# A change to a kernel

A Trainium2 kernel in Tile. Each change is traced through the code before it is run; then its result is given, and at the end why.

## The inputs

From the reference program:

~~~python
D_MODEL = 1024
BATCH = 1
SEQ = 256
DEPTH = 2
N_MIXERS = 2
N_NSA_LAYERS = (DEPTH + N_MIXERS - 1) // N_MIXERS
N_SSD_LAYERS = DEPTH // N_MIXERS
NSA_HEADS = 16
NSA_HEAD_DIM = 64
NSA_KV_GROUPS = 4
NSA_HEADS_PER_GROUP = NSA_HEADS // NSA_KV_GROUPS
COMP_BLOCK = 32
COMP_STRIDE = 16
COMP_HIDDEN = 256
SEL_BLOCK = 64
N_SELECT = 16
N_LOCAL_BLOCKS = 2
WINDOW = 512
N_BRANCHES = 3
WIN_Q_BLOCK = 128
SEL_Q_BLOCK = 16
NSA_Q_DIM = NSA_HEADS * NSA_HEAD_DIM
NSA_KV_DIM = NSA_KV_GROUPS * NSA_HEAD_DIM
NSA_PROJ_DIM = NSA_Q_DIM + 2 * N_BRANCHES * NSA_KV_DIM + NSA_HEADS * N_BRANCHES
SSD_EXPAND = 2
SSD_D_INNER = SSD_EXPAND * D_MODEL
SSD_HEAD_DIM = 64
SSD_HEADS = SSD_D_INNER // SSD_HEAD_DIM
SSD_GROUPS = 4
SSD_STATE = 128
SSD_CONV = 4
SSD_CHUNK = 128
SSD_CONV_DIM = SSD_D_INNER + 2 * SSD_GROUPS * SSD_STATE
SSD_PROJ_DIM = SSD_D_INNER + SSD_CONV_DIM + SSD_HEADS
FFN_HIDDEN = 2816
FFN_CONV = 3
RMS_EPS = 1e-6
NEG_INF = -1e30
SEL_FORCE = 1e9
DEPTH_2 = 1
CHUNK = 64
def setup_inputs(seed=0):
    out = dict(first_inputs(seed))
    for name, value in second_inputs(seed + 1).items():
        if name != "x":
            out[name + "_2"] = value
    return out
def setup_inputs(seed=0):
    import zlib
    import numpy as np
    out = dict(_drawn_inputs(seed))
    spreads = {}
    factors = {'ssd_conv_b': 2.93,
     'ssd_d': 3.053,
     'mem_norm_2': 35.19,
     'norm_pre_mix_2': 3.568,
     'norm_post_mix_2': 6.568,
     'norm_pre_ffn_2': 14.532,
     'norm_post_ffn_2': 91.483,
     'gdn_out_norm_2': 75.183}
    for name, (base, spread) in spreads.items():
        noise = np.random.default_rng([zlib.crc32(name.encode()), seed]).standard_normal(out[name].shape)
        drawn = base * np.exp(spread * noise) if base else spread * noise
        out[name] = __import__('jax').numpy.asarray(drawn.astype(out[name].dtype))
    for name, factor in factors.items():
        out[name] = (out[name] * factor).astype(out[name].dtype)
    return out
~~~

## The kernel

This version passes the check below. Parts that the changes do not touch are left out, as marked.

~~~python
from collections import deque
from contextlib import ExitStack, contextmanager
import numpy as np
import concourse.bass as bass
import concourse.bacc as bacc
import concourse.tile as tile
from concourse import mybir
F32 = mybir.dt.float32
F32R = mybir.dt.float32r
BF16 = mybir.dt.bfloat16
AF = mybir.ActivationFunctionType
ALU = mybir.AluOpType
AX = mybir.AxisListType
PSUM = bass.MemoryType.PSUM
P = 128
S = 256
D = 1024
KT = D // P
FFN = 2816
NPAIR = FFN // P
# ... lines 21 to 26 stand in the diff
STAGES = ("nsa", "ffn0", "ssd", "ffn1", "gdn", "ffn2")
# ... lines 28 to 33 stand in the diff
BF = (1.7, 1.8, 2.5, 0.0, 1.5, 1.2, 1.5, 1.3, 1.2, 1.5, 2.5, 1.5, 1.5, 2.5, 1.5, 1.5, 1.5, 1.5)
GF = (5.0, 5.3, 2.2, 0.0, 1.3, 0.0, 3.8, 0.0, 0.0, 5.2, 5.7, 2.6, 1.3, 0.0, 0.6, 0.0, 0.0, 0.8, 0.0, 2.5, 0.0, 0.0, 5.3, 0.9, 2.0, 0.3, 0.0, 9.0, 15.1, 28.2, 3.0, 6.1, 0.0, 0.0, 1.3, 0.2, 2.3, 0.9, 1.8, 0.0, 0.5, 0.9, 0.0, 1.3, 0.7, 1.3, 0.0, 0.0, 0.0, 4.0, 2.1, 1.2, 1.3, 0.0, 1.0, 0.0, 0.3, 1.2, 0.0, 0.0, 2.1, 9.5, 0.0, 19.3)
W_POOL = ()
W_AHEAD = 62
TAP = 9
TAPG = 0
LEAD_N = 108
# ... lines 41 to 49 left out
POOL_E = 1
# ... lines 51 to 57 left out
    cols, at = [], 0
# ... lines 59 to 70 left out
    same = (i[:, None] // 64 == i[None, :] // 64).astype(np.float32)
# ... lines 72 to 97 left out
PARAM_COLS = {}
DBG = None
def _pack_params(inp):
    cols, at = [], 0
# ... lines 102 to 113 left out
    def rows(v):
# ... lines 115 to 197 left out
class X:
    def __init__(self):
        self.hi, self.lo = [], []
        self.r = self.rb = self.tail = None
class Net:
# ... lines 203 to 206 left out
        self.cp = pool("cp", 1)
        self.wp = pool("wp", W_BUFS)
        self.xp = pool("xp", 1)
        self.np_ = pool("np", 2)
# ... lines 211 to 216 left out
        self.hold = ()
        self.rest = False
        self.pool_lo = 0
        self.lead = 0
        self.before_pool = None
        self.last = self.squared = ()
        self.stage = 0
        self.paces = deque()
    def tail(self, what, n):
        full = [self.cp.tile([P, KT * 48], dt, tag=f"tail{i}", name=self.nm("tail")) for i, dt in enumerate((F32, F32R, F32R))]
        raw, hi, lo = [v[:, :KT * n].rearrange("p (k n) -> p k n", k=KT) for v in full]
        self.nc.sync.dma_start(full[0][:, :KT * n], self.ap[what])
        return raw, hi, lo, full[0]
    def nm(self, s):
        self.n += 1
        return f"{s}_{self.n}"
    def bank(self, kind="b"):
        if kind == "acc":
            return self.pa.tile([P, 512], F32, tag="acc", name=self.nm("acc"))
        return self.pb.tile([P, 512], F32, tag=kind, name=self.nm(kind))
# ... lines 237 to 239 left out
    def pc(self, name, i=0, n=1):
        o, first = PARAM_COLS[name] + i, PARAM_COLS["rest"]
        return self.par0[:, o:o + n] if o < first else self.par[:, o - first:o - first + n]
    def mm(self, out, lhsT, rhs, start=True, stop=True):
        n = 1
        for v in rhs.shape[1:]:
            n *= v
        m = 1
        for v in lhsT.shape[1:]:
            m *= v
        one = max(m, n) / 2400 + 0.002 if lhsT.dtype != F32 else 2 * max(m * 2, n * 2) / 2400 + 0.004
        self.pe += one
        self.nc.tensor.matmul(out, lhsT, rhs, start=start, stop=stop, skip_group_check=True)
    def tr(self, out, in_):
        self.pe += 0.107
        n = in_.shape[0]
        self.nc.tensor.transpose(out, in_, self.c("ident", n)[:, :n])
    def add(self, label, gen):
        self.q.append((label, gen))
    def fill(self, us):
        goal = self.pe + us
        while self.q and self.pe < goal:
            self._step()
# ... lines 263 to 274 left out
        before, self.lead = self.lead, lead
# ... lines 276 to 278 left out
    def run(self, gen):
        for _ in gen:
            pass
# ... lines 282 to 288 left out
    def split(self, src, hi, lo, lo_engine=None):
        self.nc.scalar.activation(hi, src, AF.Copy)
        return (lo_engine or self.nc.vector).tensor_sub(lo, src, hi.bitcast(F32))
    def raw(self, name, s):
        raw = self.wp.tile([P, SLAB], F32, tag="raw", name=self.nm("raw"), bufs=RAW_BUFS)
        self.nc.sync.dma_start(raw, self.ap[name][s])
        return raw
    def slab(self, name, s):
        raw = self.raw(name, s)
        return [self.halves(raw[:, c * 1024:c * 1024 + 1024]) for c in range(2)]
    def first_slabs(self, name, tail, src):
        nc = self.nc
        raws = [self.wp.tile([P, SLAB], F32, tag="raw", name=self.nm("raw"), bufs=RAW_BUFS) for _ in range(2)]
        ws = [[self.pair() for _ in range(2)] for _ in range(2)]
        nc.sync.dma_start(self.par0, self.ap["params"][:, :self.par0.shape[1]])
        for k in range(0, KT, 2):
# ... lines 305 to 308 left out
            if k == 0 and tail is not None:
                tail = self.tail(*tail)
# ... lines 311 to 318 left out
        return [self.wp.tile([P, 1024], F32R, tag=f"w{e}", name=self.nm(f"w{e}")) for e in ("hi", "lo")]
    def halves(self, raw):
        hi, lo = self.pair()
        self.nlo += 1
        with self.after(*self.hold) as st:
            st.enter_context(self.tc.high_priority(offset=W_AHEAD))
            pool = self.pool_lo and self.nlo % self.pool_lo == 0
            if pool and self.before_pool is not None:
                st.enter_context(self.tc.issue_after(self.before_pool.ins))
            self.split(raw, hi, lo, self.nc.gpsimd if pool else None)
        return hi, lo
    def wk(self, w, k, cs):
        return [t.rearrange("p (k c) -> p k c", k=4)[:, k % 4, cs] for t in w[k // 4]]
    def mm3(self, ps, whi, wlo, xhi, xlo, start, stop):
        self.mm(ps, whi, xhi, start, False)
        self.mm(ps, whi, xlo, False, False)
        self.mm(ps, wlo, xhi, False, stop)
    def up(self, name, s, x, evac, tok=False):
        w = self.slab(name, s)
        ps = self.bank("u")
        for c in range(2):
            cs = slice(c * P, c * P + P)
# ... lines 341 to 349 left out
    def down(self, w, accs, y, first, last, tts=(0, 1)):
        for tt in tts:
            ts = slice(tt * P, tt * P + P)
            for half in range(2):
                cs = slice(512 * half, 512 * half + 512)
                self.mm3(accs[2 * tt + half], y[0][:, ts], y[1][:, ts], w[0][:, cs], w[1][:, cs], first, last)
                yield 2 * tt + half
    def stat(self, ps, sq, first, last, ones=None):
        for tt in range(2):
            self.mm(ps[:, tt:tt + 1], sq[:, tt * P:tt * P + P], self.ones_d if ones is None else ones,
                    first and tt == 0, last and tt == 1)
    def rpow(self, ps, gain=1.0, eps=EPS, pool=None):
        nc = self.nc
        pool = pool or self.np_
        ms = pool.tile([P, 2], F32, tag="ms", name=self.nm("ms"))
        self.mean = nc.vector.tensor_scalar(ms, ps[:, :2], eps, None, op0=ALU.add)
        r = pool.tile([P, 2], F32, tag="rs", name=self.nm("rs"), bufs=3)
        self.before_pool = nc.gpsimd.tensor_tensor(r, ms, self.mhalf.to_broadcast([P, 2]), op=ALU.pow)
        if gain != 1.0:
            nc.vector.tensor_scalar(r, r, gain, None, op0=ALU.mult)
        return r
    def warm(self, n):
        ps = self.bank("u") if n else None
        for _ in range(n):
            self.mm(ps[:, :P], self.ones, self.ones)
    def rbank(self, r):
        pr = self.bank()
        for tt in range(2):
            self.mm(pr[:, tt * P:tt * P + P], r[:, tt:tt + 1].to_broadcast([P, P]), self.c("ident"))
        return pr
    @contextmanager
    def after(self, *instructions):
        with ExitStack() as st:
            for ins in instructions:
                st.enter_context(self.tc.issue_after(ins.ins))
            yield st
    @contextmanager
    def urgent(self):
        E = mybir.EngineType
        with self.tc.manual_schedule(engines={E.Activation, E.DVE, E.Pool}), self.tc.high_priority(offset=URGENT):
            yield
    def gains(self, pool, tag="gains"):
        self.gain_row = pool.tile([P, D], F32, tag=tag, name=self.nm("gains"))
# ... lines 393 to 404 stand in the diff
                            junk = self.np_.tile([P, 512], F32, tag="psq", name=self.nm("psq"), bufs=2)
                            self.squared = nc.scalar.activation(junk, accs[half], AF.Square, scale=1 / 32, accum_out=ss[:, half:half + 1])
            one = slice(tt, tt + 1)
            with self.urgent():
                t1 = []
                for half in range(2):
                    t1.append(self.np_.tile([P, 512], F32, tag="t1", name=self.nm("t1"), bufs=4))
                    nc.vector.tensor_tensor(t1[half], accs[2 * tt + half], self.gain_row[:, 512 * half:512 * half + 512], op=ALU.mult)
                nc.vector.scalar_tensor_tensor(ms[:, one], ss[:, 2 * tt:2 * tt + 1], EPS, ss[:, 2 * tt + 1:2 * tt + 2], op0=ALU.add, op1=ALU.add)
                nc.gpsimd.tensor_tensor(r[:, one], ms[:, one], self.mhalf, op=ALU.pow)
# ... lines 415 to 475 stand in the diff
            return nc.scalar.activation(h, src[k // 2][:, k % 2], AF.Copy, scale=self.pc(gain, k))
        def second(k):
            l = self.xp.tile([P, S], F32R, tag=f"xlo{k}", name=self.nm("xlo"))
            x.lo.append(l)
            dve = nc.vector.scalar_tensor_tensor(l, src[k // 2][:, k % 2], self.pc(gain, k), x.hi[k].bitcast(F32), op0=ALU.mult, op1=ALU.subtract)
            sq = self.np_.tile([P, S], F32, tag="sq" if k else "sqs", name=self.nm("sq"), bufs=3 if k else 1)
            nc.scalar.activation(sq, src[k // 2][:, k % 2], AF.Square)
            sqs.append(sq)
            if k:
                pool = nc.gpsimd.tensor_add(sqs[0], sqs[0], sq)
                if k == KT - 1:
# ... lines 487 to 501 stand in the diff
            for k in range(KT):
                self.mm3(ps[:n, :S], tail[1][:, k], tail[2][:, k], x.hi[k], x.lo[k], k == 0, k == KT - 1)
                yield
            flat = tail[3][:n, :S]
            nc.scalar.activation(flat, ps[:n, :S], AF.Copy)
            yield
            x.tail = ps[:, S:]
            for tt in range(2):
                self.tr(x.tail[:, 64 * tt:64 * tt + n], flat[:, tt * P:tt * P + P])
        rest = tails()
        with self.urgent():
            for k in range(KT if left is None else 0):
                first(k)
                if k % 2 == 0:
                    prepare(k)
                self.hold = second(k),
# ... lines 518 to 543 stand in the diff
            then(x)
        self.fill(BF[3 * self.stage])
        if left is None:
            self.stat(st, sqs[0], True, True)
# ... lines 548 to 566 stand in the diff
        return p
    def conv(self, u, p, w, i, taps, bias=None, pool=None):
        nc = self.nc
        col = lambda t: self.pc(w, i * taps + t)
        if bias is None:
            nc.scalar.activation(u, p, AF.Copy, scale=col(taps - 1))
        else:
            nc.scalar.activation(u, p, AF.Identity, scale=col(taps - 1), bias=self.pc(bias, i))
        if pool is not None:
            nc.scalar.activation(pool, p, AF.Copy, scale=col(taps - 2))
            nc.gpsimd.tensor_add(u[:, 1:], u[:, 1:], pool[:, :S - 1])
        for sh in range(1 if pool is None else 2, taps):
            nc.vector.scalar_tensor_tensor(u[:, sh:], p[:, :S - sh], col(taps - 1 - sh), u[:, sh:], op0=ALU.mult, op1=ALU.add)
    def silu2(self, out, u, th):
        self.nc.scalar.activation(th, u, AF.Tanh, scale=0.5)
        self.nc.vector.scalar_tensor_tensor(out, th, 1.0, u, op0=ALU.add, op1=ALU.mult)
    def softplus(self, pool, x, n, shape):
        nc = self.nc
        t = lambda s: pool.tile([P, n], F32, tag=f"sp{s}", name=self.nm("sp" + s), bufs=1)
        ab, e, z, w, p, o = t("ab"), t("e"), t("z"), t("w"), t("p"), t("o")
        nc.vector.scalar_tensor_tensor(ab, x, -1.0, x, op0=ALU.mult, op1=ALU.max)
        nc.scalar.activation(e, ab, AF.Exp, scale=-1.0)
# ... lines 589 to 618 left out
        self.mhalf = mk("mhalf", 1, -0.5)
# ... lines 620 to 633 left out
    def ffn(self, i, conv, left, gain_pre, mem=None):
        nc = self.nc
        with self.tc.tile_pool(name=f"ffn{i}", bufs=3) as fp:
            t = lambda s, dt=F32, b=2: fp.tile([P, S], dt, tag=s, name=self.nm(s), bufs=b)
            ys = {}
            def act(j):
                def evac(ps, x):
                    p = self.scaled(fp, ps, x.rb)
                    if conv:
                        uv, ug = t("uv"), t("ug")
                        self.conv(ug, p[:, 1], f"fcw{i}", NPAIR + j, 3, f"fcb{i}")
                        self.conv(uv, p[:, 0], f"fcw{i}", j, 3, f"fcb{i}")
                    else:
                        uv, ug = p[:, 0], p[:, 1]
                    sg, y, yhi, ylo = t("sg"), t("y"), t("yhi", F32R, 6), t("ylo", F32R, 6)
                    last = nc.scalar.activation(sg, ug, AF.Silu)
                    nc.vector.tensor_mul(y, uv, sg)
                    self.last = last, self.split(y, yhi, ylo)
# ... lines 652 to 665 stand in the diff
            for j in range(3, NPAIR):
                if j == POOL_TO:
                    self.pool_lo = 0
                    self.gains(fp)
                    if mem is not None:
                        prepare = self.mem_kv(fp, mem, i == 1)
                if j >= POOL_TO and mem is not None:
                    next(prepare, None)
# ... lines 674 to 682 stand in the diff
        mm = self.mm
        with self.tc.tile_pool(name="nsa", bufs=1) as ap:
            t = lambda s, shape, dt=F32, b=1: ap.tile(shape, dt, tag=s, name=self.nm(s), bufs=b)
            w2 = t("w2", [P, 2, 2, 64])
            F = [t(f"F{v}", [P, 16, 4, 16]) for v in range(2)]
            for v in range(2):
                nc.gpsimd.memset(F[v][:, :, :, 15:], 0.0)
            kt = [t(f"kt{gp}", [P, 2, S]) for gp in range(2)]
            vt = [t(f"vt{tt}", [P, 2, S]) for tt in range(2)]
            qT = [t(f"q{i}", [P, S]) for i in range(8)]
            def blocks(v):
                def evac(ps, x):
                    p = self.scaled(ap, ps, x.rb, "fp", 1)
                    for g in range(4):
                        e = slice(64 * (g % 2), 64 * (g % 2) + 64)
                        q = p[e, g // 2, :].rearrange("p (n m r) -> p r m n", n=16, m=8)
                        for r in range(2):
                            pos = self.pc(f"cpos{v}{r}", 0, 16)
                            for half in range(2):
                                hs = slice(8 * half, 8 * half + 8)
                                nc.vector.tensor_tensor(F[v][64 * r:64 * r + 64, hs, g, :15], q[:, r, :, half:half + 15],
                                                        pos[e, hs, None].to_broadcast([64, 8, 15]), op=ALU.add)
                return evac
            def keys(b):
                def evac(ps, x):
                    for gp in range(2):
                        nc.vector.tensor_tensor(kt[gp][:, b, :], ps[:, gp * S:gp * S + S], x.rb, op=ALU.mult)
                return evac
            def values(b):
                def evac(ps, x):
                    for tt in range(2):
                        nc.scalar.activation(vt[tt][:, b, :], ps[:, tt * S:tt * S + S], AF.Copy, scale=x.r[:, tt:tt + 1])
# ... lines 715 to 722 left out
            x = self.enter(left, hx, "gain00", "nsa_up", [blocks(0), blocks(1)], ("nsa_gate", 48),
                           then=lambda x: self.add("k0", up(2, x, keys(0))))
# ... lines 725 to 805 left out
            def scores(gp, qt, hh, e):
# ... lines 807 to 817 left out
                for b in range(2):
                    nc.scalar.activation(p[:, b, :], s3[:, b, :], AF.Exp, scale=r8[:, qt:qt + 1], bias=mx[:, b:b + 1],
                                         accum_out=den[:, b:b + 1])
# ... lines 821 to 825 left out
            def gather(gp, qt):
# ... lines 827 to 830 left out
                def weigh():
                    pts, v, first, last = todo.pop(0)
# ... lines 833 to 835 left out
                for e in range(2):
                    pt = self.bank()
                    for hh in range(4):
                        self.tr(pt[:15, hh * P:hh * P + P], pcs[gp][:, qt, hh * 2 + e, :15])
                    pct = t("pct", [16, 512], b=2)
                    nc.scalar.activation(pct[:15], pt[:15], AF.Copy)
                    pts.append(pct[:15])
                    yield
                todo.append((pts, lambda e: vc[:15, 2 * gp + e, :], True, False))
                for b in range(2):
                    for kk in range(qt + 1):
                        pts = []
                        for e in range(2):
                            pt = self.bank()
                            for hh in range(4):
                                self.tr(pt[:, hh * P:hh * P + P], prs[gp, qt, hh, e][:, b, kk * P:kk * P + P])
# ... lines 852 to 854 left out
                            else:
                                nc.scalar.activation(pb, pt, AF.Copy)
                            pts.append(pb)
                            yield
                        weigh()
                        todo.append((pts, lambda e, b=b, kk=kk: vt[kk][:, b, (2 * gp + e) * 64:(2 * gp + e) * 64 + 64], False,
                                     b == 1 and kk == qt))
                        yield
                yield
                weigh()
                po3 = po.rearrange("p (h q) -> p h q", h=4)
                qs = slice(qt * P, qt * P + P)
                ohi, olo = os[gp]
                nc.scalar.activation(ohi[:, :, qs], po3, AF.Copy)
# ... lines 869 to 881 stand in the diff
            self.add("q3", up(9, x, queries(3)))
            each(0, 0)
            self.add("g00", gather(0, 0))
            each(0, 1)
            self.need("q3")
            compressed(1)
            self.add("g01", gather(0, 1))
            each(1, 0)
            self.add("g10", gather(1, 0))
            each(1, 1)
            self.drain()
            out = project(0)
            for _ in range(NSA_OUT):
# ... lines 895 to 903 stand in the diff
        with self.tc.tile_pool(name="ssd", bufs=1) as sp:
            t = lambda s, shape, dt=F32, b=1: sp.tile(shape, dt, tag=s, name=self.nm(s), bufs=b)
            out = {}
            def convsilu(key, i, b=1):
                def evac(ps, x):
                    p = self.scaled(sp, ps, x.rb)
                    u, o = t("u", [P, 2, S], b=2), t(key if b == 1 else key[0], [P, 2, S], b=b)
                    for c in range(2):
                        self.conv(u[:, c], p[:, c], "scw", i + c, 4, "scb", self.np_.tile([P, S], F32, tag="sq", name=self.nm("tap"), bufs=3) if c < TAP else None)
# ... lines 913 to 915 left out
            def gate(key):
                def evac(ps, x):
                    u, o = self.scaled(sp, ps, x.rb), t("z", [P, 2, S], b=4)
# ... lines 919 to 921 left out
            up = lambda s, x, e: self.up("ssd_up", s, x, e)
            xs = lambda g, s, x: up(4 + 2 * g + s, x, convsilu(f"x{g}{s}", 4 * g + 2 * s, 4))
            zs = lambda g, s, x: up(12 + 2 * g + s, x, gate(f"z{g}{s}"))
            x = self.enter(left, None, "gain10", "ssd_up", [convsilu("B0", 16), convsilu("C0", 20)], ("ssd_dt", 32),
                           then=lambda x: (setattr(self, "pool_lo", POOL_E), self.add("z00", zs(0, 0, x))))
            self.pool_lo = POOL_P
            with self.tc.high_priority(offset=URGENT // 2):
                xd = t("xd", [P, 64])
                for tt in range(2):
                    nc.vector.scalar_tensor_tensor(xd[:, 32 * tt:32 * tt + 32], x.tail[:, 64 * tt:64 * tt + 32], x.r[:, tt:tt + 1],
                                                   self.pc("sdtb", 0, 32), op0=ALU.mult, op1=ALU.add)
                dt = self.softplus(sp, xd, 64, None)
                ea, da, dth = t("ea", [P, 32]), t("da", [P, 64]), t("dth", [P, 2, 32])
                nc.scalar.activation(ea, self.pc("salog", 0, 32), AF.Exp)
# ... lines 936 to 939 left out
                nc.vector.tensor_scalar(dsk, self.pc("sd", 0, 16), 0.5, None, op0=ALU.mult)
            self.need("z00")
            self.run(xs(0, 0, x))
            self.add("x01", xs(0, 1, x))
            self.fill(SD)
            ps = self.bank()
            for c in range(2):
                mm(ps[:, 32 * c:32 * c + 32], self.c("tri"), da[:, 32 * c:32 * c + 32])
            mm(ps[:, 64:96], self.ones, da[:, :32])
            acs, boff = t("acs", [P, 96]), t("boff", [P, 32])
            nacs = t("nacs", [P, 32])
            with self.tc.high_priority(offset=URGENT // 2):
                nc.scalar.activation(acs, ps[:, :96], AF.Copy)
                nc.vector.tensor_sub(boff, acs[:, 64:], acs[:, :32])
                nc.vector.tensor_scalar(nacs, acs[:, :32], -1.0, None, op0=ALU.mult)
            self.fill(1.5)
            ps = self.bank()
            for c in range(2):
                self.tr(ps[:32, c * P:c * P + P], acs[:, 32 * c:32 * c + 32])
            ah = t("ah", [64, S], F32R)
            nc.scalar.activation(ah[:32], ps[:32, :S], AF.Copy)
            nc.vector.tensor_sub(ah[32:64], ps[:32, :S], ah.bitcast(F32)[:32])
            def products(g):
                B, C = out[f"B{g // 2}"][:, g % 2], out[f"C{g // 2}"][:, g % 2]
                ps = self.bank()
                mm(ps[:, :S], B[:, :P], C)
                mm(ps[:, S:384], B[:, P:], C[:, P:])
                cbg = t("cb", [P, 3 * P], b=2)
                nc.scalar.activation(cbg[:, :S], ps[:, :S], AF.Copy, scale=0.25)
# ... lines 969 to 982 stand in the diff
                for e in range(2):
                    h = 8 * g + 2 * i + e
                    mm(pr[:, e * S:e * S + S], self.sel32[:, h:h + 1].to_broadcast([64, P]), ah, e == 0, False)
                mm(pr.rearrange("p (e c l) -> p e c l", e=2, c=2)[:, :, 0], self.c16[:, P:2 * P],
                   self.c16[:, None, :P].to_broadcast([P, 2, P]), False, True)
                dd = t("dd", [P, 2, P], b=2)
                heads = [(e, 8 * g + 2 * i + e, e * S) for e in range(2)]
                for e, h, o in heads:
                    nc.vector.tensor_scalar(dd[:, e], pr[:, o + P:o + S], acs[:, 32 + h:33 + h], 0.0, op0=ALU.subtract, op1=ALU.min)
# ... lines 992 to 998 left out
            def mix(g, i, w, xdt):
                py = self.bank()
                for c in range(2):
                    for e in range(2):
                        mm(py[64 * e:64 * e + 64, c * P:S], xdt[:, c, 2 * i + e, :], w[:, e, c * S:c * S + S - c * P],
# ... lines 1004 to 1007 left out
            def gated(g, s):
# ... lines 1009 to 1011 left out
                nc.scalar.activation(sq, o, AF.Square)
                sqs[g, s] = sq
            def normed(g):
# ... lines 1015 to 1021 left out
                rb = t("rg", [P, S], b=2)
# ... lines 1023 to 1031 left out
            for g in range(4):
# ... lines 1033 to 1044 left out
                with self.tc.high_priority(offset=W_FIRST):
                    ws = [weights(g, 0)]
                if g == 0:
                    self.need("x01")
                self.fill(SQ[g])
                for c in range(2):
                    ps = self.bank()
                    for i in range(4):
                        self.tr(ps[:, i * P:i * P + P], out[f"x{g}{i // 2}"][:, i % 2, c * P:c * P + P])
                    nc.vector.tensor_tensor(xdt[:, c], ps.rearrange("p (h d) -> p h d", h=8),
                                            dth[:, c, 8 * g:8 * g + 8, None].to_broadcast([P, 8, 64]), op=ALU.mult)
                if g:
# ... lines 1057 to 1059 left out
                    self.add(f"o{g - 1}", project(g - 1))
                for i in range(5):
                    if 0 < i < 4:
                        with self.tc.high_priority(offset=W_FIRST):
                            ws.append(weights(g, i))
                    if i:
                        mix(g, i - 1, ws[i - 1], xdt)
# ... lines 1067 to 1069 left out
                            gated(g, i - 3)
                    if i < 4:
                        self.fill(SP[4 * g + i])
                if g < 3:
                    self.need(f"x{g + 1}1")
                else:
                    self.fill(SE)
# ... lines 1077 to 1085 stand in the diff
        x = X()
        mt = t("memT", [P, KT, S])
        nc.sync.dma_start(mt, self.ap["memT"].rearrange("p (k s) -> p k s", k=KT))
        tot = t("msum", [P, S])
        def prepare():
            for k in range(KT):
                h, l = t(f"mhi{k}", [P, S], F32R), t(f"mlo{k}", [P, S], F32R)
                g = self.pc("mem_norm_2", k)
                with self.after(*self.last):
                    nc.scalar.activation(h, mt[:, k], AF.Copy, scale=g)
                    nc.vector.scalar_tensor_tensor(l, mt[:, k], g, h.bitcast(F32), op0=ALU.mult, op1=ALU.subtract)
                    sq = tot if k == 0 else t("msq", [P, S], b=2)
                    nc.scalar.activation(sq, mt[:, k], AF.Square)
                    if k:
                        nc.gpsimd.tensor_add(tot, tot, sq)
                x.hi.append(h)
                x.lo.append(l)
                yield
            ps = self.bank()
            self.stat(ps, tot, True, True)
            x.r = self.rpow(ps, pool=mp)
            yield
            pr = self.rbank(x.r)
            x.rb = t("mrb", [P, S])
            nc.scalar.activation(x.rb, pr[:, :S], AF.Copy)
# ... lines 1111 to 1127 left out
    def gdn(self, left):
        nc = self.nc
        self.paces = deque(GF)
        mm = self.mm
        with self.tc.tile_pool(name="gdn", bufs=1) as gp:
# ... lines 1133 to 1145 left out
            x = self.enter(left, None, "norm_pre_mix_2", "gdn_up", [conv2(two(kn, 0), 8), conv2(two(kn, 1), 10)], ("gdn_ab", 16),
                           then=lambda x: (setattr(self, "pool_lo", POOL_E), self.add("k2", up(2, x, conv2(two(kn, 2), 12)))))
# ... lines 1148 to 1157 left out
            def attention():
                ps_, pts_, yy = {}, {}, [None]
                def scores(h):
# ... lines 1161 to 1168 left out
                    for tt in range(2):
                        nc.scalar.activation(p[:, tt], p3[:, tt], AF.Exp, scale=rsc[:, tt:tt + 1], bias=mx[:, tt:tt + 1],
                                             accum_out=den[:, tt:tt + 1])
# ... lines 1172 to 1175 left out
                def turn(h):
                    pt = self.bank()
                    for k in range(2):
                        for tt in range(2):
                            self.tr(pt[:, k * S + tt * P:k * S + tt * P + P], ps_[h][:, tt, k * P:k * P + P])
                    pts_[h] = t("u", [P, 512], b=2)
                    nc.scalar.activation(pts_[h], pt, AF.Copy)
# ... lines 1183 to 1241 left out
            cs = lambda tt, c: slice(tt * P + 64 * c, tt * P + 64 * c + 64)
# ... lines 1243 to 1245 left out
            half = lambda a, tt: a[:, 8 * tt:8 * tt + 8]
            def each(f, kind="acc"):
                pss = [self.bank(kind) for _ in range(2)]
# ... lines 1249 to 1266 left out
            def rows(ps, n):
# ... lines 1268 to 1281 left out
            def sums(a, n, ones, add, gain):
# ... lines 1283 to 1289 left out
                ms, r = t("l2m", [P, 16], b=2), t("l2r", [P, 16], b=2)
# ... lines 1291 to 1296 left out
            def scale(a, rh):
# ... lines 1298 to 1309 left out
            xp, yt = t("xp", [P, 16, 32]), t("yt", [P, 16, 32])
# ... lines 1311 to 1436 left out
            def scan(hg):
# ... lines 1438 to 1442 left out
                for n in range(4):
                    tt, c = n // 2, n % 2
                    old, new = sts[:, (n + 1) % 2], sts[:, n % 2]
# ... lines 1446 to 1470 left out
            def norm(hg):
# ... lines 1472 to 1476 left out
                for i in range(0, 4, 2):
# ... lines 1478 to 1481 left out
                    rb = t("u", [P, 2, S], b=2)
                    nc.scalar.activation(rb, ps.rearrange("p (c s) -> p c s", c=2), AF.Copy)
                    for c in range(2):
                        h = H[i + c]
                        y = spare("sq", 3)
                        nc.vector.scalar_tensor_tensor(y, o[:, i + c], self.pc("gon"), rb[:, c], op0=ALU.mult, op1=ALU.mult)
# ... lines 1488 to 1493 left out
            accs = []
            order = [8, 9, 10, 11, 0, 1, 2, 3, 4, 5, 6, 7]
            def prepared(k):
                if k % 2 == 0:
                    wd[0] = self.slab("gdn_out", k // 2)
                hi = self.xp.tile([P, S], F32R, tag=f"xhi{k % KT}", name=self.nm("yhi"))
                lo = self.xp.tile([P, S], F32R, tag=f"xlo{k % KT}", name=self.nm("ylo"))
                self.split(ymem[k - 8] if k >= 8 else zs[0][:, k], hi, lo)
                return wd[0][k % 2], (hi, lo)
            def project(ks):
                for k in ks:
                    w, y = prepared(k)
                    if not accs:
                        accs.extend(self.bank("acc") for _ in range(4))
                    yield from self.down(w, accs, y, k == 8, False)
            wd = [None]
# ... lines 1510 to 1518 stand in the diff
        net = Net(tc, ctx, ap, out)
        net.start()
        net.stage = STAGES.index(stages[0])
        left = None
        if "nsa" in stages:
            with net.ahead(LEAD_N):
                left = net.nsa(left)
        with tc.tile_pool(name="kv0", bufs=1) as kv0:
            if "ffn0" in stages:
                left = net.ffn(0, True, left, "gain02", kv0)
            if "ssd" in stages:
                with net.ahead(LEAD_S):
                    left = net.ssd(left)
            with tc.tile_pool(name="kv1", bufs=1) as kv1:
                if "ffn1" in stages:
                    left = net.ffn(1, True, left, "gain12", kv1)
                if "gdn" in stages:
                    net.start_rest()
                    for i, kv in enumerate((kv0, kv1)):
                        if f"ffn{i}" not in stages:
                            with tc.tile_pool(name="mem", bufs=1) as mp:
                                net.run(net.mem_kv(mp, kv, i == 1))
                                net.drain()
                    with net.ahead(LEAD_G):
                        left = net.gdn(left)
        if "ffn2" in stages:
            net.ffn(2, False, left, "norm_pre_ffn_2")
def make(arrays, stages=STAGES):
    nc = bacc.Bacc("TRN2", target_bir_lowering=False, num_devices=1)
    ap = {k: nc.dram_tensor(f"in_{k}_dram", a.shape, mybir.dt.from_np(a.dtype), kind="ExternalInput").ap()
          for k, a in arrays.items()}
    out = nc.dram_tensor("out_0_dram", (P, 2 * D), F32, kind="ExternalOutput").ap()
# ... lines 1551 to 1561 left out
~~~

## The check

Each version is built for the chip and then run in the instruction-level simulator with its race detector on. The run must end, and the outputs must be finite and agree with the reference within bounds. A version can fail by a data race, a semaphore race, a deadlock, NaN or inf, wrong values, a read of memory that it has not written, or a refusal by the build. The simulator fills memory that was never written with NaN and refuses most reads of bytes that still belong to an earlier tile. Tile gives a tile its slot at its first write; tiles of one tag take their slots in the order in which the code first writes them, while other ready work may be reordered; a deadlock over slots is found when the kernel is built.

## Change 1, to the kernel above

~~~diff
--- before.py
+++ after.py
@@ -21,6 +21,7 @@
 EPS = 1e-6
 SLAB = 2048
 LAG = 4
+LAST = 3
 WARM = (4, 8, 16)
 RAW_BUFS = 3
 W_BUFS = 5
@@ -28,6 +29,7 @@
 URGENT = 2000
 HOLD = 4
 TAIL_IN = 1
+NEXT = (("gain02", "ffn_up0"), ("gain10", "ssd_up"), ("gain12", "ffn_up1"), ("norm_pre_mix_2", "gdn_up"), ("norm_pre_ffn_2", "ffn_up2"))
 NSA_OUT = 2
 NF = (1.8, 4.3, 1.0, 1.7, 0.0, 25.4, 27.1, 36.4, 3.6, 0.6, 0.0, 1.7, 0.6, 0.0, 5.9, 0.0, 17.5, 0.6, 1.4, 1.6, 2.0, 0.0, 0.3, 0.9, 22.3, 0.7, 3.9, 10.1, 17.8, 8.3, 2.0, 7.7, 15.3)
 ATT = 1
@@ -393,12 +395,47 @@
         self.nc.sync.dma_start(self.gain_row, self.ap["post_gains"][self.stage])
     def leave(self, items, accs):
         nc = self.nc
+        more = self.stage < len(STAGES) - 1
         left = X()
         left.r = self.np_.tile([P, 2], F32, tag="xr", name=self.nm("xr"))
         ss, sh, ms, r = [self.np_.tile([P, n], F32, tag=f"post{i}", name=self.nm("post")) for i, n in enumerate((4, 2, 4, 2))]
+        if more:
+            gain, name = NEXT[self.stage]
+            raws = [self.raw(name, i) for i in range(2)]
+            left.ws = [[], []]
+            self.hold = ()
+            self.pool_lo = 0
+        left.quarter = lambda c, i: left.ws[i].append(self.halves(raws[i][:, c * 1024:c * 1024 + 1024]))
+        turned = {}
+        def turn(half, tt):
+            turned[half, tt] = self.bank()
+            for k in range(4):
+                self.tr(turned[half, tt][:, k * P:k * P + P], self.h[tt][:, (4 * half + k) * P:(4 * half + k) * P + P])
+        def feature(k, tt):
+            if tt == 0:
+                for v, e in ((left.hi, "hi"), (left.lo, "lo")):
+                    v.append(self.xp.tile([P, S], F32R, tag=f"x{e}{k}", name=self.nm(f"x{e}")))
+            ts = slice(tt * P, tt * P + P)
+            h, l = left.hi[k][:, ts], left.lo[k][:, ts]
+            ps = turned[k // 4, tt][:, k % 4 * P:k % 4 * P + P]
+            act = nc.scalar.activation(h, ps, AF.Copy, scale=self.pc(gain, k))
+            return act, nc.vector.scalar_tensor_tensor(l, ps, self.pc(gain, k), h.bitcast(F32), op0=ALU.mult, op1=ALU.subtract)
+        def stat(tt):
+            one = slice(tt, tt + 1)
+            junk = self.np_.tile([P, D], BF16, tag="psq", name=self.nm("psq"), bufs=2)
+            nc.scalar.activation(junk, self.h[tt], AF.Square, scale=1 / 32, accum_out=sh[:, one])
+            nc.vector.tensor_scalar(ms[:, 2 + tt:3 + tt], sh[:, one], EPS, None, op0=ALU.add)
+            self.before_pool = nc.gpsimd.tensor_tensor(left.r[:, one], ms[:, 2 + tt:3 + tt], self.mhalf, op=ALU.pow)
+        left.turn, left.feature, left.stat = turn, feature, stat
+        covered = len(self.q) > 0
+        if more and not covered:
+            left.quarter(0, 0)
+            left.quarter(0, 1)
         for tt in range(2):
             for n, (w, y) in enumerate(items):
                 last = n == len(items) - 1
+                if last and tt and more:
+                    turn(0, 0)
                 for half in self.down(w, accs, y, False, last, (tt,)):
                     if last:
                         with self.urgent():
@@ -415,61 +452,37 @@
                 for half in range(2):
                     h = self.h[tt][:, 512 * half:512 * half + 512]
                     self.added = nc.vector.scalar_tensor_tensor(h, t1[half], r[:, one], h, op0=ALU.mult, op1=ALU.add)
-                    if self.stage == len(STAGES) - 1:
+                    if not more:
                         nc.sync.dma_start(self.out[:, D * tt + 512 * half:D * tt + 512 * half + 512], h)
-            def stat(one=one, tt=tt):
-                junk = self.np_.tile([P, D], BF16, tag="psq", name=self.nm("psq"), bufs=2)
-                nc.scalar.activation(junk, self.h[tt], AF.Square, scale=1 / 32, accum_out=sh[:, one])
-                nc.vector.tensor_scalar(ms[:, 2 + tt:3 + tt], sh[:, one], EPS, None, op0=ALU.add)
-                self.before_pool = nc.gpsimd.tensor_tensor(left.r[:, one], ms[:, 2 + tt:3 + tt], self.mhalf, op=ALU.pow)
-            if tt == 0:
-                early = stat
-        if self.stage < len(STAGES) - 1:
-            with self.urgent():
-                early()
-        left.stat = stat
-        if self.stage < len(STAGES) - 1:
-            self.fill(BF[3 * self.stage + 2])
-        self.covered = len(self.q) > 0
+            if more and not covered and tt == 0:
+                left.quarter(1, 0)
+                left.quarter(1, 1)
+        if more:
+            turn(1, 0)
         self.drain()
+        if covered:
+            for c in range(2):
+                for i in range(2):
+                    left.quarter(c, i)
         self.stage += 1
         return left
-    def enter(self, left, src, gain, name, evacs, tail=None, tok=(False, False), then=None):
+    def enter(self, left, src, gain, name, evacs, tail=None, then=None):
         nc = self.nc
-        x = X()
+        x = X() if left is None else left
         self.nlo = 0
         if left is None:
             ws, prepare, tail = self.first_slabs(name, tail, src)
             self.start_rest()
             self.warm(WARM[2])
         else:
+            ws = left.ws
             if tail is not None:
                 tail = self.tail(*tail)
                 self.split(*tail[:3])
-            raws = [self.raw(name, s) for s in range(2)]
-            ws = [[], []]
-            self.hold = ()
-            self.pool_lo = 0
-            quarter = lambda c, s: ws[s].append(self.halves(raws[s][:, c * 1024:c * 1024 + 1024]))
-            for c, s in ((0, 0), (0, 1), (1, 0)):
-                quarter(c, s)
         pss = [self.bank("acc") for _ in range(2)]
         if left is None:
             st = self.bank()
         sqs = []
-        turned = {}
-        def turn(k, tt):
-            if k // 2 not in turned:
-                turned[k // 2] = self.bank()
-            o = k % 2 * S + tt * P
-            self.tr(turned[k // 2][:, o:o + P], self.h[tt][:, k * P:k * P + P])
-        def feature(k):
-            h, l = [self.xp.tile([P, S], F32R, tag=f"x{e}{k}", name=self.nm(f"x{e}")) for e in ("hi", "lo")]
-            x.hi.append(h)
-            x.lo.append(l)
-            ps = turned[k // 2][:, k % 2 * S:k % 2 * S + S]
-            act = nc.scalar.activation(h, ps, AF.Copy, scale=self.pc(gain, k))
-            return act, nc.vector.scalar_tensor_tensor(l, ps, self.pc(gain, k), h.bitcast(F32), op0=ALU.mult, op1=ALU.subtract)
         def first(k):
             h = self.xp.tile([P, S], F32R, tag=f"xhi{k}", name=self.nm("xhi"))
             x.hi.append(h)
@@ -487,15 +500,28 @@
                     self.hold += (pool,)
             return dve
         def products(k):
-            for w, ps, tk in zip(ws, pss, tok):
+            for w, ps in zip(ws, pss):
                 for c in range(2):
                     cs = slice(c * P, c * P + P)
-                    out = ps[:, c * S:c * S + S]
-                    first, last = k == 0 and c == 0, k == KT - 1 and c == 1
-                    if tk:
-                        self.mm3(out, x.hi[k][:, cs], x.lo[k][:, cs], *self.wk(w, k, slice(0, S)), first, last)
-                    else:
-                        self.mm3(out, *self.wk(w, k, cs), x.hi[k], x.lo[k], first, last)
+                    self.mm3(ps[:, c * S:c * S + S], *self.wk(w, k, cs), x.hi[k], x.lo[k], k == 0 and c == 0, k == KT - 1 and c == 1)
+        def by_token(k, tt):
+            ts = slice(tt * P, tt * P + P)
+            hi, lo = x.hi[k][:, ts], x.lo[k][:, ts]
+            outs = [ps[:, tt * S:tt * S + S] for ps in pss]
+            whs = [self.wk(w, k, slice(0, S)) for w in ws]
+            f, l = k == 0 and tt == 0, k == KT - 1 and tt == 1
+            for out, wh in zip(outs, whs):
+                self.mm(out, hi, wh[0], f, False)
+            for out, wh in zip(outs, whs):
+                self.mm(out, lo, wh[0], False, False)
+            for out, wh in zip(outs, whs):
+                self.mm(out, hi, wh[1], False, l)
+        rows = []
+        def away(tt):
+            for i, ps in enumerate(pss):
+                if tt == 0:
+                    rows.append(self.np_.tile([P, 512], F32, tag="t1", name=self.nm("rows"), bufs=4))
+                nc.scalar.activation(rows[i][:, tt * S:tt * S + S], ps[:, tt * S:tt * S + S], AF.Copy, scale=x.r[:, tt:tt + 1])
         def tails():
             ps = self.bank("acc")
             n = tail[1].shape[2]
@@ -518,26 +544,20 @@
                 products(k)
                 if TAIL_IN and tail is not None:
                     next(rest)
-        if left is not None:
-            for k in range(4):
-                turn(k, 0)
-            if not self.covered:
-                self.warm(WARM[1])
-            for k in range(4):
-                turn(k, 1)
         with self.urgent():
-            for k in range(0 if left is None else KT):
-                new = feature(k)
-                if k == 1:
-                    quarter(1, 1)
-                if k == 3:
-                    left.stat()
-                products(k)
-                if k in (1, 3):
-                    for j in range(4):
-                        turn(k + 3 + j % 2, j // 2)
-                if k == HOLD:
-                    self.hold = new
+            for tt in range(0 if left is None else 2):
+                for k in range(KT):
+                    new = left.feature(k, tt)
+                    by_token(k, tt)
+                    if tt == 0 and k in (4, 6):
+                        left.turn(k // 2 - 2, 1)
+                    if tt == 1 and k == HOLD:
+                        self.hold = new
+                    if k == (7, 5)[tt]:
+                        left.stat(0) if tt == 0 else away(0)
+                if tt:
+                    left.stat(1)
+                    away(1)
         if tail is not None:
             self.add("tail", rest)
         if then is not None:
@@ -548,19 +568,28 @@
             with self.urgent():
                 x.r = self.rpow(st)
         else:
-            x.r = left.r
+            turned = X()
+            for i, e in enumerate(evacs):
+                ps = self.bank("acc")
+                for c in range(2):
+                    for tt in range(2):
+                        self.tr(ps[:, c * S + tt * P:c * S + tt * P + P], rows[i][:, tt * S + c * P:tt * S + c * P + P])
+                e(ps, turned)
         self.fill(BF[3 * self.stage + 1])
         pr = self.rbank(x.r)
         x.rb = self.np_.tile([P, S], F32, tag="rb", name=self.nm("rb"))
         with self.urgent():
             nc.scalar.activation(x.rb, pr[:, :S], AF.Copy)
         self.hold = ()
-        for e, ps in zip(evacs, pss):
-            e(ps, x)
+        if left is None:
+            for e, ps in zip(evacs, pss):
+                e(ps, x)
         if tail is not None:
             self.need("tail")
         return x
     def scaled(self, pool, ps, rb, tag="p", bufs=2):
+        if rb is None:
+            return ps.rearrange("p (c s) -> p c s", c=2)
         p = pool.tile([P, 2, S], F32, tag=tag, name=self.nm(tag), bufs=bufs)
         with self.tc.high_priority(offset=URGENT // 2):
             self.nc.vector.tensor_tensor(p, ps.rearrange("p (c s) -> p c s", c=2), rb[:, None, :].to_broadcast([P, 2, S]), op=ALU.mult)
@@ -652,14 +681,16 @@
                     ys[j] = (yhi, ylo)
                 return evac
             up = lambda j, x: self.up(f"ffn_up{i}", j, x, act(j))
-            wd, accs = [None], []
+            wd, accs, items = [None], [], []
             def down(j):
                 if j == 0:
                     accs.extend(self.bank("acc") for _ in range(4))
                 if j % 2 == 0:
                     wd[0] = self.slab(f"ffn_down{i}", j // 2)
-                if j < NPAIR - 2:
+                if j < NPAIR - LAST:
                     self.run(self.down(wd[0][j % 2], accs, ys.pop(j), j == 0, False))
+                else:
+                    items.append((wd[0][j % 2], ys.pop(j)))
             x = self.enter(left, None, gain_pre, f"ffn_up{i}", [act(0), act(1)], then=lambda x: self.add("up2", up(2, x)))
             self.pool_lo = POOL_LO
             self.need("up2")
@@ -674,9 +705,9 @@
                 self.run(up(j, x))
                 if j >= LAG:
                     down(j - LAG)
-            for j in range(NPAIR - LAG, NPAIR - 1):
+            for j in range(NPAIR - LAG, NPAIR):
                 down(j)
-            return self.leave([(wd[0][j % 2], ys.pop(j)) for j in (NPAIR - 2, NPAIR - 1)], accs)
+            return self.leave(items, accs)
     def nsa(self, left):
         nc = self.nc
         self.paces = deque(NF)
@@ -869,13 +900,17 @@
                 nc.vector.tensor_sub(olo[:, :, qs], po3, ohi.bitcast(F32)[:, :, qs])
             accs = []
             y = lambda gp, k: (os[gp][0][:, k, :], os[gp][1][:, k, :])
-            def project(gp, n=2):
+            items = []
+            def project(gp):
                 if not accs:
                     accs.extend(self.bank("acc") for _ in range(4))
-                for s in range(n):
-                    w = self.slab("nsa_out", gp * 2 + s)
-                    for kk in range(2):
-                        yield from self.down(w[kk], accs, y(gp, 2 * s + kk), gp + s + kk == 0, False)
+                for k in range(4):
+                    if k % 2 == 0:
+                        w = self.slab("nsa_out", gp * 2 + k // 2)
+                    if 4 * gp + k < KT - LAST:
+                        yield from self.down(w[k % 2], accs, y(gp, k), gp + k == 0, False)
+                    else:
+                        items.append((w[k % 2], y(gp, k)))
             each = lambda gp, qt: [(scores(gp, qt, hh, e), self.pace()) for hh in range(4) for e in range(2)]
             compressed(0)
             self.gains(ap, "F0")
@@ -895,9 +930,8 @@
                 next(out)
             self.add("g11", between(gather(1, 1), out, 1))
             self.drain()
-            self.run(project(1, 1))
-            w = self.slab("nsa_out", 3)
-            return self.leave([(w[kk], y(1, 2 + kk)) for kk in range(2)], accs)
+            self.run(project(1))
+            return self.leave(items, accs)
     def ssd(self, left):
         nc = self.nc
         mm = self.mm
@@ -969,14 +1003,17 @@
                 nc.vector.scalar_tensor_tensor(cbg[:, S:], ps[:, S:384], 0.25, self.c("tri"), op0=ALU.mult, op1=ALU.mult)
                 return cbg
             cb = {}
-            accs, ys = [], {}
-            def project(g, n=2):
+            accs, ys, items = [], {}, []
+            def project(g):
                 if not accs:
                     accs.extend(self.bank("acc") for _ in range(4))
-                for s in range(n):
-                    w = self.slab("ssd_out", 2 * g + s)
-                    for kk in range(2):
-                        yield from self.down(w[kk], accs, ys[g][2 * s + kk], g + s + kk == 0, False)
+                for k in range(4):
+                    if k % 2 == 0:
+                        w = self.slab("ssd_out", 2 * g + k // 2)
+                    if 4 * g + k < 2 * KT - LAST:
+                        yield from self.down(w[k % 2], accs, ys[g][k], g + k == 0, False)
+                    else:
+                        items.append((w[k % 2], ys[g][k]))
             def weights(g, i):
                 ee = t("ee", [P, 2, 3 * P], b=2)
                 pr = self.bank()
@@ -1077,9 +1114,8 @@
                     normed(g)
                     self.drain()
             self.pool_lo = 0
-            self.run(project(3, 1))
-            w = self.slab("ssd_out", 7)
-            return self.leave([(w[kk], ys[3][2 + kk]) for kk in range(2)], accs)
+            self.run(project(3))
+            return self.leave(items, accs)
     def mem_kv(self, mp, kv, tokens):
         nc = self.nc
         t = lambda s, shape, dt=F32, b=1: mp.tile(shape, dt, tag=s, name=self.nm(s), bufs=b)
@@ -1510,9 +1546,9 @@
             self.add("out", project(order[:8]))
             norm(1)
             self.drain()
-            self.run(project(order[8:-2]))
+            self.run(project(order[8:-LAST]))
             self.pool_lo = 0
-            return self.leave([prepared(k) for k in order[-2:]], accs)
+            return self.leave([prepared(k) for k in order[-LAST:]], accs)
 def build(tc, ap, out, stages):
     with ExitStack() as ctx:
         ctx.enter_context(tc.manual_schedule(engines={mybir.EngineType.PE}))
~~~

### Trace

1. Hunks in order.
- Constants `LAST = 3` and `NEXT`, one (gain, slab) pair for each stage but the last.
- `leave`: takes `raws` (tag raw), fills `left.ws` by `quarter` (tags whi/wlo), defines `turn` (b banks), `feature` (xhi/xlo) and `stat`; puts `turn(0,0)` and `turn(1,0)` ahead of `drain`.
- `enter`: `x = left`; the old turns, features and quarters go.
- `by_token` writes the acc banks token-major; `away` copies to `rows` (tag t1).
- `enter`'s loop runs tt by k, then transposes rows into new acc banks and calls the evacs with an empty `X()`.
- `scaled` returns the PSUM view when rb is None.
- ffn, nsa, ssd and gdn hold three items instead of two.

2. Does `NEXT` match the callers? Stage 0 (nsa) gives gain02/ffn_up0, and `net.ffn(0, True, left, "gain02", ...)` agrees. Stage 1 gives gain10/ssd_up, 2 gives gain12/ffn_up1, 3 gives norm_pre_mix_2/gdn_up, 4 gives norm_pre_ffn_2/ffn_up2. All five agree with the calls. It is indexed before `self.stage += 1`.

3. Items and flags.
- ffn (NPAIR 22): j=18 runs; 19, 20, 21 go to items. 19 takes half 1 of the slab loaded at 18; 20 and 21 share the next slab.
- nsa: threshold 5, so gp=1 runs k=0 and holds k=1,2,3. The first flag `gp + k == 0` is true once.
- ssd: threshold 13, so g=3 holds k=1,2,3.
- gdn: `order[8:-3]` is [4], items are 5, 6, 7; prepared(5) finds `wd[0]` from k=4, prepared(6) loads anew. Tags xhi5 to xhi7 are distinct.

Every product occurs exactly once per token half, with stop on the last item.

4. Weight slots, W_BUFS 5. Items hold three pairs; uncovered, `quarter(0,0)` and `(0,1)` make five. `quarter(1,0)`, placed after the tt=0 turn of the loop, needs a sixth. It waits for item 0's pair, whose last reader is the tt=1 n=0 down. Could that down wait on the quarter? It reads only items and accs[2], accs[3]; no. `quarter(1,1)` then takes item 1's pair. The later `turn(0,0)` needs h[0], written by the tt=0 DVE add. There is no cycle.

Covered case: two raws are held through `drain`, so drained slabs share the third of RAW_BUFS 3, one after another; quarters follow the drain, in order (0,0),(0,1),(1,0),(1,1). Either way `ws[i]` gets c=0 before c=1, as `wk` needs with `w[k // 4]`.

5. b banks. The count of b slots is in left-out lines; suppose only two. (0,0) and (1,0) occupy both. `turn(0,1)` at tt=0, k=4 needs (0,0) released: features 0 to 3 have read it. `turn(1,1)` at k=6 (6//2-2=1) needs (1,0) released, whose last reader is `feature(7,0)`, later in code. Does feature(7,0) need anything behind that turn on the PE? It reads (1,0) and writes xhi7/xlo7, whose older readers are matmuls of the stage before; ACT order before it holds features only. So it finishes and the PE goes on.

Covered drains are a sharper case: the features that read both b banks come after the queued work in code. The printed `up` uses `bank("u")`; the rest of mem_kv's queued work is left out, so nothing is concluded from it.

6. PSUM flags in `by_token`. tt=0, k=0: the hi product has start, clearing the whole bank's bits and writing columns 0-255. k=1..7 accumulate. tt=1, k=0: f is False; columns 256-511 have clear bits, so it overwrites, then accumulates. The Trainium skill's PSUM page gives this as one way in which a second group with disjoint columns in a bank can begin. Both banks get their own start.

Shapes: stationary [128 features, 128 tokens], moving [128, 256], output [128 tokens, 256]. Legal.

7. `away(0)` at tt=1, k=5 reads columns 0-255 while the bank's other columns are accumulating. Collision? Tile's same-bank tracking puts ACT after by_token(5,1) and before by_token(6,1). by_token(6,1) needs feature(6,1), after `away(0)` on ACT; `away(0)` needs feature(5,1), before it. No ring. Its scale x.r[:,0] comes from `stat(0)`, issued at tt=0, k=7; x.r[:,1] from `stat(1)` just before `away(1)`. Both writers precede their readers.

8. Order around `feature(0,1)`: it needs turn(0,1), behind by_token(4,0), which needs the c=1 quarters. Those are traced in `leave`, outside `urgent`, earlier in code, and need nothing from enter; closed.

9. rows. Tag t1, 4 slots, same [P,512] F32 shape: leave uses four, rows take the two of tt=0 after their DVE add. `away(0)` and `away(1)` fill 0-511. Transposes read `tt*S + c*P` and write `c*S + tt*P`: column block c, token block tt, exactly the old feature-major layout. The scale r was applied per token, so multiplying again by rb must be skipped; `turned.rb` is None and `scaled` skips it.

10. acc banks in enter, taking four as `leave` needs for its accs. pss take two, tail one, evac 0 the fourth; evac 1 takes a pss bank released by `away(1)`, or the tail comes afterwards. Leave's accs were read by t1 earlier. x.tail holds one until after enter; enough remains.

11. Operands of the PSUM p. `conv`: ACT reads p; DVE `scalar_tensor_tensor` reads p and u, one PSUM tensor. GpSimd in `conv` adds u and `pool`, both SBUF. ffn2: Silu reads ug, `tensor_mul(y, uv, sg)` has one PSUM input. The body of gdn's conv2 is left out. The `then` products still take x with x.rb, set after the same two `fill` budgets as before.

12. Last stage: `if covered:` lacks `more`, and raws would be undefined. ffn2 has mem None and `need("up2")`; no other queue entry is visible, so covered is expected False.

13. Half-written x tiles: feature(k,0) writes columns 0-127, by_token(k,0) reads those only; feature(k,1) fills the rest before tails or up2 read whole tiles. left.r in tag xr has two slots, each outliving one stage. Closed.

14. Nothing printed fails. The riskiest new access is turn(1,1) wanting a b slot before feature(7,0) in code, closed by `feature` reading only `turned[k // 4, tt]`; next is the b pair whose readers come after `drain` in code, partly unseen. The forecast is that the version passes, with a slot deadlock as the leading alternative.

Verdict before the run: it passes the check (chance of passing: 77 in 100).

### Result

The version passed the check. It also gave the right result on a Trainium2 chip.

## Why change 1 passed

A near version deadlocked:

~~~text
DeadlockException: Deadlock detected!
Tile tail_1737_9408 (needed by I-9411, InstDMACopy from kernel.py::230) is waiting for a slot of tag 'tail0' of pool 'cp' (bufs=1); all of that tag's slots are held by tail_821_4415.
Tile whi_812_4297 (needed by I-4299, InstActivation from kernel.py::292) is waiting for a slot of tag 'whi' of pool 'wp' (bufs=5); all of that tag's slots are held by whi_791_4187, whi_793_4191, whi_799_4234, whi_801_4238, whi_810_4293.
Tile raw_881_4774 (needed by I-4775, InstDMACopy from kernel.py::296) is waiting for a slot of tag 'raw' of pool 'wp' (bufs=3); all of that tag's slots are held by raw_809_4291, raw_815_4351, raw_859_4667.
[cut]
~~~

From that version to this one:

~~~diff
--- before.py
+++ after.py
@@ -428,5 +428,6 @@
             self.before_pool = nc.gpsimd.tensor_tensor(left.r[:, one], ms[:, 2 + tt:3 + tt], self.mhalf, op=ALU.pow)
         left.turn, left.feature, left.stat = turn, feature, stat
-        if more:
+        covered = len(self.q) > 0
+        if more and not covered:
             left.quarter(0, 0)
             left.quarter(0, 1)
@@ -454,11 +455,14 @@
                     if not more:
                         nc.sync.dma_start(self.out[:, D * tt + 512 * half:D * tt + 512 * half + 512], h)
-            if more and tt == 0:
+            if more and not covered and tt == 0:
                 left.quarter(1, 0)
                 left.quarter(1, 1)
         if more:
             turn(1, 0)
-            self.fill(BF[3 * self.stage + 2])
         self.drain()
+        if covered:
+            for c in range(2):
+                for i in range(2):
+                    left.quarter(c, i)
         self.stage += 1
         return left
~~~

The easiest place to break is the weight pool: `wp` gives whi 5 slots, and four quarters occupy four until `by_token` in `enter` reads them, after `self.drain()`.

The near version took all four whenever `more` held. Its message fits a count of names. whi_791 and whi_793 are the first two quarters. Four names follow (two psq, two t1), then whi_799 and whi_801, the last two. After a bank, two psq, two t1 and another bank comes raw_809, likely the first slab of queued work. Its first half, whi_810, took the fifth slot and whi_812 waited.

A queued slab needs both halves: `wk` picks `w[k // 4]`, so summing over k spans the pair. The quarters are freed only by products that follow the drain in the manual PE order, so nothing moves. The later tail0 and raw waits are likely consequences.

In this version `covered = len(self.q) > 0` sends that case to the `if covered:` block after `self.drain()`. With an empty queue the early quarters are safe: three item pairs plus two make five, and the later two follow item pairs that the tt=1 products release.

The rule, one slot per live tile of a tag and a build-time deadlock check, comes from the check's description and the message. Removing `self.fill` alone is not run.

The trace in hindsight. The forecast was right. Step 4 decided it: five pairs without queued work, and "quarters follow the drain" otherwise. It did not count what the other order costs: four quarters plus the two halves of one queued slab make six against five. The closing step instead ranked a b bank first, which the near run does not show.

Step 5's "ACT order before it holds features only" is true of the order that `urgent` fixes: the quarters' `self.split` and, where there is a tail, the tail's split put activations earlier in the code, but outside `urgent`. The conclusion stands.

Steps 5 and 10 rested on left-out lines for the b and acc slot counts, and step 11 on the unseen body of conv2. The pass settles that these slots sufficed, and that outputs agreed with `scaled` returning the PSUM view when rb is None, since `away` has already applied r to those rows.

To carry over. When a change prefetches the next stage's weights before queued work is drained, add the prefetched tiles to what one queued item must hold at once and compare with the tag's slots, since the PE's fixed order can put the prefetched tiles' readers after the drain.
